# A change to a kernel

A Trainium2 kernel in Tile. Each change is traced through the code before it is run; then its result is given, and at the end why.

## The inputs

From the reference program:

~~~python
D_MODEL = 1024
BATCH = 1
SEQ = 256
DEPTH = 2
N_A_LAYERS = DEPTH // 2
N_B_LAYERS = DEPTH - N_A_LAYERS
POOL_WINDOWS = (2, 4, 8, 16)
N_POOL_GROUPS = len(POOL_WINDOWS)
POOL_GROUP = D_MODEL // N_POOL_GROUPS
HEAD_DIM = 64
N_HEADS = D_MODEL // HEAD_DIM
MOBA_BLOCK = 256
MOBA_TOPK = 3
Q_BLOCK = 128
NUM_BUCKETS = 32
MAX_DISTANCE = 128
D_FF = -(-8 * D_MODEL // (3 * 256)) * 256
EPS = 1e-6
DEPTH_2 = 1
CTX_LEN = 256
GRID_W = 64
HG_HEADS = 4
HG_DK = 128
HG_DV = 128
HG_KEY_WIDTH = HG_HEADS * HG_DK
HG_WIDTH = HG_HEADS * HG_DV
HG_CHUNK = 16
CM_CHUNK = 128
CM_GROUPS = 4
CM_WIDTH = 512
CM_GROUP_DIM = CM_WIDTH // CM_GROUPS
ROWS_PER_CHUNK = CM_CHUNK // GRID_W
SPLIT_IDX = (HG_KEY_WIDTH, 2 * HG_KEY_WIDTH, 3 * HG_KEY_WIDTH, 3 * HG_KEY_WIDTH + HG_WIDTH,
             3 * HG_KEY_WIDTH + 2 * HG_WIDTH, 3 * HG_KEY_WIDTH + 2 * HG_WIDTH + 2 * CM_WIDTH)
D_IN = 3 * HG_KEY_WIDTH + 2 * HG_WIDTH + 2 * CM_WIDTH + 2 * D_MODEL
N_EXPERTS = 64
TOP_K = 8
def setup_inputs(seed=0):
    out = dict(first_inputs(seed))
    for name, value in second_inputs(seed + 1).items():
        if name != "x":
            out[name + "_2"] = value
    return out
def setup_inputs(seed=0):
    import zlib
    import numpy as np
    out = dict(_drawn_inputs(seed))
    spreads = {}
    factors = {'ctx_2': 4.952,
     'c_ctx_2': 5.013,
     'g_post_ffn_2': 4.032,
     'lb_logits_2': 6.733,
     'g_hgrn_out_2': 2.775,
     'cm_ln_b_2': 5.651}
    for name, (base, spread) in spreads.items():
        noise = np.random.default_rng([zlib.crc32(name.encode()), seed]).standard_normal(out[name].shape)
        drawn = base * np.exp(spread * noise) if base else spread * noise
        out[name] = jnp.asarray(drawn.astype(out[name].dtype))
    for name, factor in factors.items():
        out[name] = (out[name] * factor).astype(out[name].dtype)
    return out
~~~

## The kernel

This version passes the check below. Parts that the changes do not touch are left out, as marked.

~~~python
from contextlib import ExitStack
import numpy as np
import concourse.bass as bass
import concourse.tile as tile
from concourse import mybir
from concourse.bass import ds
F32 = mybir.dt.float32
F32R = mybir.dt.float32r
BF = mybir.dt.bfloat16
I32 = mybir.dt.int32
AF = mybir.ActivationFunctionType
ALU = mybir.AluOpType
AX = mybir.AxisListType
# ... lines 14 to 16 left out
D = 1024
T = 256
NF = 22
TAIL = 2
EPS = 1e-6
BIG = 1.0e30
N_EX = 64
# ... lines 24 to 30 stand in the diff
NUNIT = len(UNITS)
def column_plan():
    count = {k: UNITS.count(k) * ROOM[k][0] for k in "HMS"}
    assert sum(count.values()) == N_EX - NFIX and 2 * UNITS[:NFIX // 2].count("F") == NFIX
    at = {"H": 0, "M": count["H"], "S": count["H"] + count["M"]}
    cols, first = [], []
    for k in UNITS[NFIX // 2:]:
        first.append(len(cols))
        for _ in range(ROOM[k][0]):
            cols.extend((at[k], s) for s in range(0, ROOM[k][1], 64))
            at[k] += 1
    return cols, first, count["H"], count["H"] + count["M"]
# ... lines 43 to 47 left out
def weight_plan():
    plan = []
    def ffn(l):
        for fb in range(NF):
            plan.extend([("gate", l, fb), ("up", l, fb)])
            if 0 <= fb - 1 < NF - TAIL:
                plan.append(("down", l, fb - 1))
            if l == 1 and fb in CTX_AT:
                plan.append(CTX_UNITS[CTX_AT.index(fb)])
        plan.extend(("down", l, f) for f in range(NF - TAIL, NF))
# ... lines 58 to 62 left out
    for n, k in (("ff", 4), ("fb", 4), ("hq", 4), ("hi", 4), ("cv", 4), ("cu", 4), ("hg", 4), ("ga", 8), ("gb", 8)):
        plan.extend((n, b) for b in range(k))
    for b in range(4):
        plan.extend([("wa", b), ("wb", b)])
    plan.extend(("out", b) for b in range(8))
    return plan
PLAN = weight_plan()
# ... lines 70 to 76 stand in the diff
F0_SPLITS = (None, None, 0)
POOL_SPLITS = (0, None, 1)
O_SPLITS = (None, None, 0)
O_TAIL = 2
AH2 = 1
FIRST = (3, 3)
DOWN_AHEAD = (0, 1)
# ... lines 84 to 88 left out
LO_PARTS = "vvvvvvvvvvvvvvvgvgvgvgvgvgvgvgvgvgvgvgvgvgvgvgvgvgvgvvvvvvvv"
# ... lines 90 to 92 left out
class Stream:
# ... lines 94 to 104 left out
    def splits(self, upto):
        nc = self.K.nc
        while self.ns <= min(upto, len(PLAN) - 1):
# ... lines 108 to 113 left out
            eng = self.lo or (nc.vector if late < 0 or LO_PARTS[late] == "v" else nc.gpsimd)
            eng.tensor_tensor(l, t, h, op=ALU.subtract)
            self.split[self.ns] = (h, l)
            self.ns += 1
    def get(self, spec, ahead=None):
        assert PLAN[self.nu] == spec, (PLAN[self.nu], spec)
        self.splits(self.nu + (self.ahead if ahead is None else ahead))
# ... lines 121 to 123 left out
class Kern:
    def __init__(self, tc, A, dbg=None):
        self.tc, self.nc, self.A, self.dbg = tc, tc.nc, A, dbg
    def dump(self, name, ap):
        if self.dbg is not None and name in self.dbg:
            self.nc.sync.dma_start(out=self.A["dbg_" + name], in_=ap)
    def psw(self, shape=(128, 512)):
        return self.ps.tile(list(shape), F32, tag="w", bufs=2, name="pw")
    def pst(self, shape=(128, 512)):
        return self.ps.tile(list(shape), F32, tag="t", bufs=2, name="pt")
    def psa(self, shape=(128, 512)):
        return self.ps.tile(list(shape), F32, tag="acc", bufs=4, name="pa")
    def small(self, shape, tag, bufs, dt=F32):
        return self.per.tile(list(shape), dt, tag=tag, bufs=bufs, name=tag)
# ... lines 138 to 152 left out
    def new_ss(self):
        return [self.small([128, 2], "ss", 8) for _ in range(2)]
    def share(self, ss, n):
        self.nc.vector.tensor_scalar(ss[:, 0:1], ss[:, 0:1], 1.0 / n, EPS, op0=ALU.mult, op1=ALU.add)
    def rstd(self, ss, n, shared=False):
        if not shared:
            self.share(ss, n)
        return self.root(ss[:, 1:2], ss[:, 0:1], n)
    def root(self, v, b, n):
# ... lines 162 to 164 left out
        nc.vector.reciprocal(r, r)
        return r
    def newton_rsqrt(self, v, y, t):
        V, P = self.nc.vector, self.nc.gpsimd
        V.tensor_scalar(t.bitcast(I32), v.bitcast(I32), 1, None, op0=ALU.logical_shift_right)
        V.tensor_scalar(y.bitcast(I32), t.bitcast(I32), -1, 0x5F3759DF, op0=ALU.mult, op1=ALU.add)
        for _ in range(3):
# ... lines 172 to 175 left out
    def scaled(self, src, r, g, h, sh=None, eng=None):
        nc = self.nc
        sl = slice(512 * h, 512 * h + 512)
        hx = self.small([128, 512], "hx", 3)
        nc.vector.scalar_tensor_tensor(hx, src[:, sl], r, g[:, sl], op0=ALU.mult, op1=ALU.mult)
        if sh is not None:
            (eng or nc.vector).tensor_tensor(hx, hx, sh[:, sl], op=ALU.add)
# ... lines 183 to 190 left out
    def t4_parts(self, pt, c, h, dst):
# ... lines 192 to 194 left out
        self.nc.vector.tensor_tensor(lo[o], pt, hi[o], op=ALU.subtract)
    def fm(self, out, w, act, nk=8, off=0):
        wh, wl = w
        ah, al = act
        for p, (a, b) in enumerate(((wh, ah), (wl, ah), (wh, al))):
# ... lines 200 to 203 left out
    def tm(self, out, act, k, c, w, lo, n, first, last):
        wh, wl = w
        ah, al = act
        cs = slice(128 * c, 128 * c + 128)
        for p, (a, b) in enumerate(((ah, wh), (ah, wl), (al, wh))):
            self.nc.tensor.matmul(out, a[:, k, cs], b[:, lo:lo + n], start=(first and p == 0), stop=(last and p == 2))
    def rows_product(self, nm, act, n_units, tail=TAIL):
        acc = [[self.psa() for _ in range(2)] for _ in range(2)]
        head, at, ws = n_units - tail, [0], {}
# ... lines 213 to 229 left out
    def boundary(self, rest, res, sums, root, half, hT, fills, ahead=1):
        self.ws.lo = self.nc.gpsimd
# ... lines 232 to 234 left out
        def parts(c, h):
            self.t4_parts(pt[c, h], c, h, hT)
# ... lines 237 to 256 left out
        parts(0, 0)
# ... lines 258 to 261 left out
        parts(0, 1)
# ... lines 263 to 268 left out
        self.ws.lo = None
        self.late = [lambda r=r: self.ada_post(*r) for r in late if r is not None]
    def boundary_early(self, rest, res, sums, root, half, hT, fills, splits):
# ... lines 272 to 278 left out
        self.ws.lo = self.nc.gpsimd
# ... lines 280 to 288 left out
        def fill(nb, h):
            if h == 0:
                ps[nb] = self.psa()
            post = self.ada_half(nb, ps[nb], h)
            if h == 1:
                posts.append(lambda: self.ada_post(*post))
# ... lines 295 to 310 left out
        self.ws.lo = None
# ... lines 312 to 329 left out
    def run(self):
        tc, nc, A = self.tc, self.nc, self.A
        with ExitStack() as ctx:
            ctx.enter_context(tc.manual_schedule())
            self.per = per = ctx.enter_context(tc.tile_pool(name="per", bufs=1))
# ... lines 335 to 347 left out
            with ExitStack() as ws_ctx:
# ... lines 349 to 357 left out
                self.ep = ctx.enter_context(tc.tile_pool(name="ep", bufs=1, side="right", reuse_waits="tile"))
# ... lines 359 to 366 left out
        self.sc = self.small([128, 8, 32], "sc", 1)
# ... lines 368 to 371 left out
    def ada_load(self, nb, tile):
        nc, A = self.nc, self.A
        two = lambda src: bass.AP(tensor=src.tensor, offset=src.offset, ap=[[0, 2], [1, 512]])
        at = 32 * (nb % 2)
        mo = self.adv[at:at + 2, 0]
        nc.sync.dma_start(out=mo, in_=two(A["b_ada"][:, 512 * nb:512 * nb + 512]))
        g = {1: "g_pre_mix", 2: "g_post_mix", 4: "g_pre_ffn", 5: "g_post_ffn"}.get(nb // 2)
        gt = None
        if g:
            gt = self.adv[at:at + 2, 1]
            nc.sync.dma_start(out=gt, in_=two(A[g][:, 512 * (nb % 2):512 * (nb % 2) + 512]))
        ts = []
        def half():
            t = tile()
            nc.sync.dma_start(out=t, in_=A["ada"][2 * nb + len(ts)].rearrange("p k n -> p (k n)"))
            ts.append(t)
# ... lines 388 to 395 left out
    def ada_half(self, nb, ps, h):
        ts, mo, gt = self.ada_land[nb]
        for g in range(4):
            self.nc.tensor.matmul(ps[32 * g:32 * g + 32, :], self.sc[:, 4 * h + g, :],
                                  ts[h][:, 512 * g:512 * g + 512], start=(h == 0), stop=(h == 1))
        return nb, ps, mo, gt
    def ada_post(self, nb, ps, mo, gt):
# ... lines 403 to 406 left out
        if gt is not None:
# ... lines 408 to 413 left out
    def lower_bounds(self, p):
# ... lines 415 to 419 left out
        def work():
# ... lines 421 to 423 left out
            nc.vector.tensor_tensor(l0, l0, m, op=ALU.subtract)
            nc.vector.tensor_tensor(l1, l1, m, op=ALU.subtract)
            nc.scalar.activation(l, l, AF.Exp)
            nc.vector.tensor_tensor(m, l0, l1, op=ALU.add)
            nc.vector.reciprocal(m, m)
# ... lines 429 to 453 left out
    def pool_mixer(self, p):
# ... lines 455 to 459 left out
        for _ in range(NWARM):
            nc.tensor.matmul(ps[:, 0:256], z[:, 0:128], z[:, 0:256], start=True, stop=True)
        hs = [slice(512 * e, 512 * e + 512) for e in range(2)]
        g = self.small([128, 1024], "grow", 3)
        pm = p.tile([128, 4, 384], F32, tag="bias", name="pm")
        def gains(e):
            src = A["norm_mixer"]
            nc.sync.dma_start(out=g[:, hs[e]], in_=bass.AP(tensor=src.tensor, offset=src.offset + 512 * e, ap=[[0, 128], [1, 512]]))
        for c in range(2):
            for sl in hs:
# ... lines 470 to 475 left out
        sc = self.row(A["pool_scale"], 0, 1024, nc.sync)
# ... lines 477 to 485 left out
        def gained(c, e):
            nc.vector.tensor_tensor(h[:, c, hs[e]], x[:, c, hs[e]], g[:, hs[e]], op=ALU.mult)
        r = []
        for c in range(2):
            self.squares(x[:, c, :], ss[c])
            r.append(self.rstd(ss[c], 1024))
# ... lines 492 to 501 left out
        for i in range(4):
            nc.vector.tensor_tensor(pw[:, i], pw[:, i], sc[:, None, 256 * i:256 * i + 256].to_broadcast([128, 2, 256]), op=ALU.mult)
# ... lines 504 to 506 left out
        for b in range(8):
            ps = self.psw([128, 256])
# ... lines 509 to 512 left out
        nc.scalar.activation(self.sc[:, :, 0:2], self.cc, AF.Silu)
# ... lines 514 to 525 left out
        self.dump("x_pool", self.x)
    def ffn(self, l, inside):
# ... lines 528 to 531 left out
        for fb in range(NF):
            ps = self.psw()
# ... lines 534 to 541 left out
            if fb == 1:
                acc.extend([self.psa() for _ in range(2)] for _ in range(2))
            if 0 <= fb - 1 < NF - TAIL:
# ... lines 545 to 550 left out
        self.ws.lo = self.nc.gpsimd
        ws = [self.ws.get(("down", l, f), NF - f + DOWN_AHEAD[l]) for f in range(NF - TAIL, NF)]
        early = ((0, 0), (0, 1), (1, 0))[:FIRST[l]]
        for c, nb in early:
            for f, w in zip(range(NF - TAIL, NF - 1), ws):
                down(f, c, nb, w)
        def rest(c, nb):
            if (c, nb) not in early:
                for f, w in zip(range(NF - TAIL, NF - 1), ws):
                    down(f, c, nb, w)
            down(NF - 1, c, nb, ws[-1])
            return acc[c][nb]
# ... lines 563 to 571 stand in the diff
        nc.scalar.copy(ah[:, 0, :], a)
        nc.gpsimd.tensor_tensor(al[:, 0, :], a, ah[:, 0, :], op=ALU.subtract)
        return ah, al
    def first_ffn(self, p):
        inside = {fb: [] for fb in range(NF)}
        def ada(nb):
            def go():
# ... lines 579 to 591 left out
        inside[1].append(work)
        inside[2].append(store)
        for i, fb in enumerate((6, 9, 12, 15)):
            inside[fb].append(lambda i=i: load_bias(i))
        slots = [0, 1, 3, 4, 7, 10, 13, 14, 16, 17, 18, 19, 20, 21]
        for nb in range(1, 8):
            a, b = slots[2 * nb - 2:2 * nb]
            inside[a].append(load(nb))
            inside[b].append(lambda nb=nb: half[nb]())
            if nb < 6:
                inside[b + 2].append(ada(nb))
        inside[2].append(self.lbt[0])
        inside[3].append(self.lbt[1])
        inside[19].append(rows)
        inside[20].append(rows2)
# ... lines 607 to 610 left out
        self.dump("x_ffn0", self.x)
    def bias_table(self, p):
        nc, A = self.nc, self.A
        oh = p.tile([32, 384], F32, tag="oh", name="oh")
        rb = p.tile([32, 16], F32, tag="rb", name="rb")
        ng = p.tile([16, 384], F32, tag="ng", name="ng")
        nc.gpsimd.dma_start(out=oh, in_=A["bucket"])
# ... lines 618 to 620 left out
        def work():
            ps = self.pst([16, 384])
            nc.tensor.matmul(ps, rb, oh, start=True, stop=True)
# ... lines 624 to 633 left out
    def attention(self, p):
# ... lines 635 to 639 left out
        hq = tuple(p.tile([128, 8, 256], F32R, tag="hq", bufs=2, name="hq") for _ in range(2))
        hx = {}
        for b in range(8):
            ps = self.psw([128, 256])
# ... lines 644 to 652 left out
        qT = [p.tile([128, 8, 256], F32, tag="qT", bufs=2, name="qT") for _ in range(2)]
        nc.gpsimd.memset(qT[0][64:128], 0.0)
        nc.gpsimd.memset(qT[1][0:64], 0.0)
        acc = [[self.psa() for _ in range(2)] for _ in range(2)]
# ... lines 657 to 664 left out
        self.dump("kT", kT)
        self.dump("v", v)
# ... lines 667 to 669 left out
        def queries(b):
            ps = self.psw([128, 256])
# ... lines 672 to 674 left out
        def scores(hp):
            S[hp] = [self.psa([128, 384]) for _ in range(2)]
# ... lines 677 to 680 left out
        def largest(hp):
# ... lines 682 to 688 left out
            for c, sl, n in halves:
                nc.vector.reduce_max(mx[hp][:, c, :], s[hp][:, :, sl], axis=AX.X)
# ... lines 691 to 696 left out
        def divide(hp):
            t, m = s[hp], sm[hp]
            nc.vector.reciprocal(m, m)
            for c, sl, n in halves:
                nc.vector.tensor_tensor(t[:, :, sl], t[:, :, sl], m[:, c, :, None].to_broadcast([128, 2, n]),
                                        op=ALU.mult)
        def turn(hp):
            pts[hp] = []
            for e in range(2):
                pp = (self.psw, self.pst)[e]([128, 384])
# ... lines 707 to 710 left out
                pts[hp].append(t)
        def values(hp):
# ... lines 713 to 719 left out
            nc.vector.tensor_tensor(oT[1][:, hp, :], po, oT[0][:, hp, :], op=ALU.subtract)
        parts = {"e": exps, "s": scores, "l": largest, "d": divide, "v": values, "t": turn}
        late = {"e": 2, "s": 1, "l": 1, "d": 2, "v": 3, "t": 2}
        step = None
        self.ws.lo = nc.gpsimd
        for i in range(11):
            for f in "eqdslvt":
# ... lines 727 to 736 left out
                elif 0 <= i - late[f] < 8:
                    parts[f](i - late[f])
        while step():
            pass
# ... lines 741 to 744 left out
        self.dump("x_attn", self.x)
    def second_ffn(self, p):
# ... lines 747 to 828 left out
        def states():
            self.S = self.per.tile([128, 2, 4, 128], F32, tag="acc8", name="S")
            for d in range(2):
                ps = self.psw([128, 4, 128])
                for h in range(4):
                    hs = slice(128 * h, 128 * h + 128)
# ... lines 835 to 880 left out
    def tile8(self, shape, dt=F32):
        return self.ep.tile(list(shape), dt, tag="ex", bufs=NEX, name="ex")
# ... lines 883 to 888 left out
    def mixer(self):
# ... lines 890 to 976 left out
        side = branches()
# ... lines 978 to 1025 left out
        for nm in ("ga", "gb"):
# ... lines 1027 to 1031 left out
            for b in range(8):
                ps = self.psw([128, 256])
# ... lines 1034 to 1040 left out
        while "done" not in state:
            step()
        bmT, aT = state["done"]
        self.post_rows = GP1, sh2, G2
        self.yT = yT = self.hT()
        for b in range(8):
# ... lines 1047 to 1050 left out
            ps = self.psa() if b in (1, 3, 5) else self.psw()
# ... lines 1052 to 1059 left out
            nc.gpsimd.tensor_tensor(yT[1][:, b, :], y1, yT[0][:, b, :], op=ALU.subtract)
# ... lines 1061 to 1065 left out
    def gelu2(self, z, dst=None):
        nc = self.nc
        t = self.scratch()[:, 0:z.shape[-1]]
        dst = t if dst is None else dst
# ... lines 1070 to 1075 left out
    def hgrn(self, kf, qT, vt, cs):
# ... lines 1077 to 1079 left out
        for _ in range(2):
            t = self.tile8([128, 2, 4, 256])
            nc.gpsimd.memset(t, 0.0)
            kq.append((t[:, 0], t[:, 1]))
# ... lines 1084 to 1092 left out
        for d in range(2):
# ... lines 1094 to 1108 left out
            def near():
                K, Q = pair()
                nc.vector.tensor_tensor(blk(Q, 16), blk(b, 16), blk(b, 16)[:, :, mid:mid + 1].to_broadcast([128, 64, 16]),
                                        op=ALU.subtract)
# ... lines 1113 to 1117 left out
            def level(L):
                v = lambda t: flat(t).rearrange("p (m two l) -> p m two l", two=2, l=L)
                M = 512 // L
                lst = L - 1 if d == 0 else 0
                tot = v(b)[:, :, src, lst:lst + 1].to_broadcast([128, M, L])
                K, Q = pair()
                Ks, Qt = v(K)[:, :, src, :], v(Q)[:, :, tgt, :]
                nc.vector.tensor_tensor(Ks, tot, v(b)[:, :, src, :], op=ALU.subtract)
# ... lines 1126 to 1131 left out
            def prod(KQ, m):
                K, Q = KQ
                for c in range(2):
# ... lines 1135 to 1138 left out
                    nc.vector.copy_predicated(at[:, c, :, sl],
                                              m[:, None, :].to_broadcast([128, 4, 128]).bitcast(I32), ps)
# ... lines 1141 to 1148 left out
            yield
            for i, L in enumerate((16, 32, 64, 128)):
                cur = level(L)
                yield
# ... lines 1153 to 1157 left out
            yield
            across(prev)
            yield
            if po is None:
                po = [self.psa() for _ in range(2)]
            for c in range(2):
                sl = slice(128 * c, 128 * c + 128)
                for h in range(4):
                    hs = slice(128 * h, 128 * h + 128)
                    terms = [(at[:, c, h, sl], vt[:, c, hs]), (e1[:, h, sl], self.S[:, d, h, :])]
                    if c == tgt:
                        terms.append((at[:, src, h, sl], vt[:, src, hs]))
                    for j, (l, r) in enumerate(terms):
                        nc.tensor.matmul(po[c][:, hs], l, r, start=first[c],
                                         stop=(d == 1 and h == 3 and j == len(terms) - 1), skip_group_check=True)
                        first[c] = False
            yield
        return po
    def post(self, ctx, ws_ctx):
        nc, x = self.nc, self.x
        V = nc.vector
# ... lines 1179 to 1181 left out
        yg = self.yg
# ... lines 1183 to 1185 left out
        while step():
            pass
        self.warm(AF.Sqrt)
        self.h2 = h2 = self.per.tile([128, 2, 2, 1024], F32R, tag="h16", name="h2")
# ... lines 1190 to 1192 left out
        self.br, self.tri8 = tmp[:, 0:64], tmp[:, 64:128].rearrange("p (a b) -> p a b", a=8)
        lg = tmp[:, 128:256].rearrange("p (c e) -> p c e", c=2)
        br = self.A["b_router"]
        nc.gpsimd.dma_start(out=self.br, in_=bass.AP(tensor=br.tensor, offset=0, ap=[[0, 128], [1, 64]]))
        nc.gpsimd.dma_start(out=self.tri8, in_=self.A["tri8"])
# ... lines 1198 to 1202 left out
        hs = [slice(512 * h, 512 * h + 512) for h in range(2)]
        def gain(c, nb, acc):
            V.tensor_tensor(yg[:, c, hs[nb]], acc, GP1[:, hs[nb]], op=ALU.mult)
        def sums(c, h, r):
            sl = hs[h]
            V.scalar_tensor_tensor(x[:, c, sl], yg[:, c, sl], r, x[:, c, sl], op0=ALU.mult, op1=ALU.add)
        def gains(c, h, eng):
            sl = hs[h]
            eng.tensor_tensor(yg[:, c, sl], x[:, c, sl], G2[:, sl], op=ALU.mult)
        def resid(c, h, r, eng):
            sums(c, h, r)
            gains(c, h, eng)
        def sqx(c, h):
            self.square(x[:, c, hs[h]], sx[c][:, h:h + 1])
# ... lines 1217 to 1226 stand in the diff
                pts[c, h] = self.pst([128, 4, 128])
                for k in range(4):
                    nc.tensor.transpose(pts[c, h][:, k, :], yg[:, c, 512 * h + 128 * k:512 * h + 128 * k + 128], self.ident)
        def copies(c, *eng):
            for h in range(2):
                o = h2T[:, 4 * h:4 * h + 4, 128 * c:128 * c + 128]
                eng[h](o, pts[c, h])
# ... lines 1234 to 1245 left out
        acc.append(first(1, 1))
# ... lines 1247 to 1257 left out
        self.eq = ctx.enter_context(self.tc.tile_pool(name="eq", bufs=1, side="left", reuse_waits="tile"))
        self.ep2 = ctx.enter_context(self.tc.tile_pool(name="ep2", bufs=1, side="left", reuse_waits="tile"))
        self.h2T = h2T = self.eq.tile([128, 8, 256], F32, tag="xg", bufs=1, name="h2T")
        self.loads(3 + NEX - 4 + NEX2)
        self.lg, pl = lg, self.psa([128, 2, 64])
        def logits(c):
            for k in range(8):
                nc.tensor.matmul(pl[:, c, :], h2T[:, k, 128 * c:128 * c + 128], wrt[:, k, :], start=(k == 0), stop=(k == 7))
        def scores(c):
            nc.scalar.activation(lg[:, c, :], pl[:, c, :], AF.Sigmoid)
# ... lines 1268 to 1275 left out
        self.shared = self.shared_products()
        self.fill(GU_AT[0])
        for h in range(2):
            second(1, h, r1)
        flip(1)
        copies(1, nc.scalar.copy, nc.scalar.copy)
        choose = self.choices()
# ... lines 1283 to 1293 stand in the diff
        nc = self.nc
# ... lines 1295 to 1307 stand in the diff
            sg = sel[:, c, :].rearrange("p (g e) -> p g e", e=8)
            for i in range(8):
                V.max(m8[:, c, i, :], sg[:, i, :])
            V.tensor_tensor(gs[:, c, :], m8[:, c, :, 0], m8[:, c, :, 1], op=ALU.add)
            V.max(top[:, c, :], gs[:, c, :])
            V.tensor_copy(g8[:, c, 0:4], top[:, c, 0:4])
            V.match_replace(gn[:, c, :], g8[:, c, :], gs[:, c, :], -3.0e38)
            V.tensor_tensor(gn[:, c, :], gn[:, c, :], gs[:, c, :], op=ALU.is_equal)
            V.copy_predicated(sg, gn[:, c, :, None].to_broadcast([128, 8, 8]).bitcast(I32),
                              self.low[:, :, None].to_broadcast([128, 8, 8]))
# ... lines 1318 to 1327 stand in the diff
        pp = self.pst([128, 2, 64])
# ... lines 1329 to 1346 stand in the diff
    def shared_expert(self):
# ... lines 1348 to 1357 stand in the diff
        for c in range(2):
            pt = self.pst([128, 2, 128])
            for f in range(2):
                nc.tensor.transpose(pt[:, f, :], act[c][:, 128 * f:128 * f + 128], self.ident)
            aT.append(keep[:, 256 * c:256 * c + 256].rearrange("p (f t) -> p f t", f=2))
            nc.scalar.copy(aT[c], pt)
        self.acc = [[self.psa() for nb in range(2)] for c in range(2)]
        def down(c, nb):
            for f in range(2):
                nc.tensor.matmul(self.acc[c][nb], aT[c][:, f, :], w[2][:, 1024 * f + 512 * nb:1024 * f + 512 * nb + 512],
                                 start=False, stop=(f == 1), skip_group_check=True)
        self.down = down
        yield
    def placement(self):
        nc, M, ei = self.nc, self.M, self.ei
        V = nc.vector
        tmp = _Arena(self.small([128, 512], "hx", 3))
        t = lambda n: tmp.tile([64, n])
        idx, given, key0 = ei[:, 0:1], ei[:, 2:3], ei[:, 3:4]
        ranks, bases = self.at[0:64, 0:NCOL], self.at[0:64, 64:64 + NCOL]
        n = N_EX - NFIX
        pc = self.pst([64, n + 1])
        for c in range(2):
            nc.tensor.matmul(pc[:, 0:n], self.ones[:, 0:64], M[:, c, 0:n], start=(c == 0), stop=(c == 1))
        for c in range(2):
            nc.tensor.matmul(pc[:, n:n + 1], M[:, c, :], self.ones[:, 0:1], start=(c == 0), stop=(c == 1))
        keys, key, rank, cnt = t(n), t(1), t(1), t(1)
        V.scalar_tensor_tensor(keys, pc[:, 0:n], float(N_EX), self.iota[0:64, 0:n], op0=ALU.mult, op1=ALU.subtract)
        V.scalar_tensor_tensor(key, pc[:, n:n + 1], float(N_EX), key0, op0=ALU.mult, op1=ALU.add)
        V.tensor_scalar(keys, keys, key, None, op0=ALU.is_gt)
        V.reduce_sum(rank, keys, axis=AX.X)
        V.tensor_copy(cnt, pc[:, n:n + 1])
        oe, ob = t(NCOL), t(NCOL)
        V.tensor_scalar(oe, ranks, rank, None, op0=ALU.is_equal)
        V.tensor_tensor(ob, oe, bases, op=ALU.mult)
        yield
# ... lines 1394 to 1400 left out
        V.tensor_tensor(less, less, given, op=ALU.mult)
        V.scalar_tensor_tensor(room, room, -64.0, less, op0=ALU.add, op1=ALU.add)
        V.tensor_tensor(cnt, cnt, room, op=ALU.add)
        self.val = self.small([64, 8], "val", 1)
        V.tensor_scalar(self.val[:, 0:4], self.iota[0:64, 0:4], float(CAP), cnt, op0=ALU.mult, op1=ALU.is_lt)
        V.tensor_scalar(room, room, 1000.0, None, op0=ALU.add)
        V.tensor_scalar(self.val[:, 4:8], self.iota[0:64, 0:4], -float(CAP), room, op0=ALU.mult, op1=ALU.add)
        yield
        self.slotp = self.small([128, 2, NCOL], "slotp", 1)
        self.Wp = self.small([128, 2, NCOL], "Wp", 1)
        yield from self.columns(oe, ob, 0.0, self.slotp, self.Wp, tmp.tile([64, 2, 128]))
    def columns(self, oe, ob, off, slots, W, tt):
        nc = self.nc
        for src, dst in ((self.slot, slots), (self.W, W)):
# ... lines 1415 to 1418 left out
            yield
            px = self.pst(dst.shape)
            for c in range(2):
                nc.tensor.matmul(px[:, c, :], tt[:, c, :], oe, start=True, stop=(dst is W))
                if dst is slots:
                    nc.tensor.matmul(px[:, c, :], self.ones[0:64, :], ob, start=False, stop=True)
            if dst is slots:
# ... lines 1426 to 1428 left out
            yield
    def overflow(self):
        nc, ei, val = self.nc, self.ei, self.val
        tmp = _Arena(self.small([128, 512], "hx", 3))
        t = lambda tag, shape: tmp.tile(list(shape))
        ne = t("ne", (64, 1))
        nc.vector.reduce_sum(ne, val[:, 0:4], axis=AX.X)
        yield
        po = self.pst([64, 1])
        nc.tensor.matmul(po, self.upper[0:64, 0:64], ne, start=True, stop=True)
        oh = t("ohl", (64, 4, NLIST))
        rk = t("rkl", (64, 1))
        for b in range(4):
            nc.vector.tensor_scalar(rk, po, float(b), None, op0=ALU.add)
            nc.vector.tensor_scalar(oh[:, b, :], self.iota[0:64, 0:NLIST], rk, val[:, b:b + 1],
                                    op0=ALU.is_equal, op1=ALU.mult)
        yield
        pe = self.pst([1, NLIST + 1])
        for b in range(4):
            nc.tensor.matmul(pe[:, 0:NLIST], ei[:, 0:1], oh[:, b, :], start=(b == 0), stop=(b == 3))
# ... lines 1449 to 1453 left out
        nc.vector.tensor_tensor(oe, oh[:, 0, :], oh[:, 1, :], op=ALU.add)
        nc.vector.tensor_scalar(ob, oh[:, 0, :], val[:, 4:5], None, op0=ALU.mult)
        for b in range(1, 4):
            if b > 1:
                nc.vector.tensor_tensor(oe, oe, oh[:, b, :], op=ALU.add)
            nc.vector.scalar_tensor_tensor(ob, oh[:, b, :], val[:, 4 + b:5 + b], ob, op0=ALU.mult, op1=ALU.add)
        self.slotx = self.small([128, 2, NLIST], "slotx", 1)
        self.Wx = self.small([128, 2, NLIST], "Wx", 1)
        yield from self.columns(oe, ob, -1000.0, self.slotx, self.Wx, t("tt", (64, 2, 128)))
    def load_unit(self, n):
        u = n - NFIX // 2
        if u < 0:
            idx = [N_EX - NFIX + 2 * n + e for e in range(2)]
        else:
            idx = self.entry(self.plan, FIRST_COL[u], ROOM[UNITS[n]][0])
        self.ex[n] = [[] for _ in idx]
        yield from self.load_experts(idx, self.ex[n])
    def load_experts(self, idx, ws):
        src = self.A["ex"]
        for i in range(3):
            for e, x in enumerate(idx):
# ... lines 1475 to 1477 left out
                ws[e].append(w)
                yield 1
    def entry(self, li, lo, n):
        return [self.nc.values_load(li[0:1, lo + j:lo + j + 1] if isinstance(lo, int) else li[0:1, ds(lo + j, 1)],
                                    engines=[ET.SP], min_val=0, max_val=N_EX - 1) for j in range(n)]
    def tiles(self):
        for i in range(3):
            if i == 2:
                for n in range(DOWN_AT):
                    yield from self.load_unit(n)
                self.wsh.append(self.tile_ex())
            self.nc.sync.dma_start(out=self.wsh[i], in_=self.A["exs"][:, 2048 * i:2048 * i + 2048])
            yield 1
        for n in range(DOWN_AT, NUNIT):
            yield from self.load_unit(n)
    def loads(self, upto):
        if self.nload == 0:
            self.feed = self.tiles()
        while self.nload < upto:
            self.nload += 1
            if next(self.feed, 0) == 0:
                break
    def experts(self):
# ... lines 1501 to 1505 left out
        def onehot(units, iota=self.iota):
            oh = self.small([128, 2, 256], "hx", 3, F32R)
            ow = pair[turn[0] % 2]
            turn[0] += 1
            for j, (slot, W) in enumerate(units):
                n = slot.shape[-1]
                shape = [128, 2, n, 128 // n]
# ... lines 1513 to 1520 stand in the diff
            for k0 in range(0, 8, 2):
                ps = self.pst([128, 2, 256])
                for j in range(2):
                    k = k0 + j
                    for i in range(4):
                        nc.tensor.matmul(ps[:, j, 0:m], self.h2[:, i // 2, i % 2, 128 * k:128 * k + 128],
                                         oh[:, i % 2, 0:m],
# ... lines 1528 to 1532 left out
            return xg, ow
        def front(ws, xg, j, inside={}):
            r, o = 128 // len(ws), 128 * j
            gu = self.psw()
            for k in range(8):
                for f in inside.get(k, ()):
                    f()
# ... lines 1540 to 1548 stand in the diff
            r = 128 // len(ws)
            for c, nb in ((0, 0), (0, 1), (1, 0)):
                scatter(c, nb)
            pt = self.pst([128, 2, 128])
            for f in range(2):
                nc.tensor.transpose(pt[:, f, :], act[:, 128 * f:128 * f + 128], self.ident)
            aT = self.small([128, 2, 128], "al", TAIL + 1)
            nc.scalar.copy(aT, pt)
            pt = self.pst([128, 256])
            for c in range(2):
                nc.tensor.transpose(pt[:, 128 * c:128 * c + 128], ow[:, c, 128 * j:128 * j + 128], self.ident)
            scatter(1, 1)
            sw = self.small([128, 1], "sw", 2)
            oT = self.small([128, 2, 128], "ah", TAIL + 1, F32R)
            nc.vector.reduce_sum(sw, pt, axis=AX.X)
# ... lines 1564 to 1566 left out
            for nb in range(2):
                y = self.psw()
                for f in range(2):
                    for e, w in enumerate(ws):
# ... lines 1571 to 1575 left out
                nc.vector.scalar_tensor_tensor(yl[:, sl], y, sw, yh[:, sl], op0=ALU.mult, op1=ALU.subtract)
            return oT, yh, yl
        def scatter(oT, *y, start=False):
            def go(c, nb, parts=(0, 1)):
                sl = slice(512 * nb, 512 * nb + 512)
                for i in parts:
# ... lines 1582 to 1590 left out
        def columns(n, given):
            u = n - NFIX // 2
            if u < 0:
                sl = slice(N_EX - NFIX + 2 * n, N_EX - NFIX + 2 * n + 2)
                return given[:, :, sl], self.W[:, :, sl]
            sl = slice(FIRST_COL[u], (FIRST_COL + [NCOL])[u + 1])
            return self.slotp[:, :, sl], self.Wp[:, :, sl]
        def two(n, given=None):
            return [columns(n + j, self.slot if given is None else given) for j in range(2)]
# ... lines 1600 to 1615 stand in the diff
            if n % 2 == 1 and n + 1 < NUNIT:
                oh = onehot(two(n + 1))
            pend = scatter(*(back(ws, act, grp[1], n % 2, pend) if n else back(ws, act, grp[1], 0)), start=(n == 0))
            next(side, None)
            if n == 0:
                next(side)
            if n == DOWN_AT:
                done += 1
# ... lines 1624 to 1627 left out
            self.loads(done + NEX + NEX2 + 12)
        all4(pend)
        n = nc.values_load(self.li[0:1, NLIST:NLIST + 1], min_val=0, max_val=NLIST - 1)
        with tc.For_i(0, n, 2) as i:
            ws = [[], []]
            for _ in self.load_experts(self.entry(self.li, i, 2), ws):
                pass
            grp = gather(*onehot([(self.slotx[:, :, ds(i, 2)], self.Wx[:, :, ds(i, 2)])]), 1)
# ... lines 1636 to 1658 left out
class _Arena:
    def __init__(self, t):
        self.t, self.at = t, 0
    def tile(self, shape):
        n = int(np.prod(shape[1:]))
        v = self.t[0:shape[0], self.at:self.at + n]
        self.at += n
        assert self.at <= self.t.shape[-1]
        if len(shape) > 2:
            names = "abcd"[:len(shape) - 1]
            v = v.rearrange("p (%s) -> p %s" % (" ".join(names), " ".join(names)),
                            **{k: int(d) for k, d in zip(names, shape[1:])})
        return v
def _prepare(I):
# ... lines 1673 to 1678 left out
    gu, dn = I["w_gate_up"], I["w_down"]
# ... lines 1680 to 1682 left out
    def unit(s):
        k = s[0]
        if k == "gate":
            return fmblk(gu[s[1]], s[2])
        if k == "up":
            return fmblk(gu[s[1]], NF + s[2])
# ... lines 1689 to 1706 left out
        if k in ("wa", "wb"):
            w = I["w_branch_a_2" if k == "wa" else "w_branch_b_2"][0]
            return np.concatenate([fmblk(w, 2 * s[1]), fmblk(w, 2 * s[1] + 1)], axis=1)
# ... lines 1710 to 1717 left out
    A["ex"] = n2(np.concatenate([
        I["w_expert_gu_2"][0].reshape(N_EX, 8, 128, 512).transpose(0, 2, 1, 3).reshape(N_EX, 128, 4096),
        I["w_expert_down_2"][0].reshape(N_EX, 2, 128, 1024).transpose(0, 2, 1, 3).reshape(N_EX, 128, 2048)], axis=2))
    A["exs"] = n2(np.concatenate([sgu.reshape(8, 128, 512).transpose(1, 0, 2).reshape(128, 4096),
                                  sdn.reshape(2, 128, 1024).transpose(1, 0, 2).reshape(128, 2048)], axis=1))
# ... lines 1723 to 1737 left out
    A["cst"] = n2(np.concatenate([np.eye(128), upper, np.ones((128, 128)), iota, np.full((128, 1), -BIG)], axis=1))
    A["lower"] = n2(upper.T)
    pm = np.zeros((256, 4, 256), np.float64)
    for g, win in enumerate((2, 4, 8, 16)):
# ... lines 1742 to 1745 left out
    A["poolm"] = n2(np.concatenate([pm[0:128], pm[128:256, :, 128:256]], axis=2))
# ... lines 1747 to 1750 left out
    oh = np.zeros((32, 384), f32)
    for m in range(127, 383):
        oh[bucket[m], m] = 1.0
    A["bucket"] = oh
# ... lines 1755 to 1760 left out
    for d in range(2):
# ... lines 1762 to 1764 left out
        for i, L in enumerate((16, 32, 64)):
            mc[:, 3 + 4 * d + i] = same(2 * L) & ~same(L) & le
    wsp = I["w_spatial_2"][0].transpose(2, 0, 1).reshape(128, 512)
    A["mcst"] = n2(np.concatenate([mc.reshape(128, 1280), wsp, np.broadcast_to(I["g_hgrn_out_2"][0], (128, 128))], axis=1))
    tri8 = np.zeros((128, 8, 8), f32)
    tri8[:] = (np.arange(8)[None, :] < np.arange(8)[:, None])[None]
    A["tri8"] = tri8
    ei = np.ones((64, 4), f32)
    ei[:, 0] = np.arange(64)
    ei[:, 2] = ei[:, 0] < N_EX - NFIX
    ei[:, 3] = -ei[:, 0] - 1.0e6 * (1.0 - ei[:, 2])
    at = np.zeros((128, 128), f32)
    at[:, 0:NCOL] = [r for r, _ in COLS]
    at[:, 64:64 + NCOL] = [-s for _, s in COLS]
    A["colat"] = at
    A["eidx"] = ei
    return A
def kernel(**inputs):
# ... lines 1783 to 1789 stand in the diff
        Kern(tc, A).run()
    r = _run(nc, [arrays], core_ids=[0])
    return r.results[0]["out"].reshape(1, T, D)
~~~

## The check

Each version is built for the chip and then run in the instruction-level simulator with its race detector on. The run must end, and the outputs must be finite and agree with the reference within bounds. A version can fail by a data race, a semaphore race, a deadlock, NaN or inf, wrong values, a read of memory that it has not written, or a refusal by the build. The simulator fills memory that was never written with NaN and refuses most reads of bytes that still belong to an earlier tile. Tile gives a tile its slot at its first write; tiles of one tag take their slots in the order in which the code first writes them, while other ready work may be reordered; a deadlock over slots is found when the kernel is built. The race detector takes semaphore waits and drains, with what follows from them, as order. Queue order serves between TensorE's matmuls and transposes, except in the row-tile case below; on another engine it does not order a compute instruction's write after an earlier compute instruction's read, whatever the distance. It also counts as data races, when nothing orders them, two engines on one PSUM bank and 32-partition quadrant, reads included; two matmuls from different row tiles of one tiling mode into one bank and quadrant; and two Pool instructions in which different Q7 cores both read or both write the same 16 partitions, the cores being counted from each operand's start partition. A wait on an engine's compute instruction covers its earlier compute instructions. Most reads of SBUF or PSUM bytes last written under another tensor's name are refused, padding included.

## Change 1, to the kernel above

~~~diff
--- before.py
+++ after.py
@@ -24,7 +24,7 @@
 CAP = 64
 NLIST = 32
 NEX = 11
-NEX2 = 6
+NEX2 = 8
 NFIX = 8
 UNITS = "FFFFSSMHMSMMHMSMMHMSMMMHSMMM"
 ROOM = {"F": (2, 64), "H": (1, 128), "M": (2, 64), "S": (4, 32)}
@@ -70,7 +70,7 @@
 GB_LOADS = (0, 0, 1, 1, 1, 3, 2, 2)
 MERGE_LOADS = (2, 3, 3, 3, 4, 4, 4, 5)
 OUT_LOADS = (5, 5, 6, 6)
-GU_AT = (4, 1, 2, 2)
+GU_AT = (3, 2, 5, 6)
 DOWN_AT = 9
 POOL_FILLS, O_FILLS = ((), ((0, 0),), ((0, 1),)), ((), ((9, 0), (9, 1)), ())
 F0_FILLS = (((6, 0), (6, 1)), ((7, 0), (7, 1)), ())
@@ -563,9 +563,9 @@
         return rest
     def swiglu(self, ps):
         nc = self.nc
-        sil = self.small([128, 256], "sil", 2)
+        sil = self.small([128, 256], "sil", 1)
         nc.scalar.activation(sil, ps[:, 0:256], AF.Silu)
-        a = self.small([128, 256], "a32", 2)
+        a = self.small([128, 256], "a32", 1)
         nc.vector.tensor_tensor(a, sil, ps[:, 256:512], op=ALU.mult)
         ah = self.small([128, 1, 256], "ah", TAIL + 1, F32R)
         al = self.small([128, 1, 256], "al", TAIL + 1, F32R)
@@ -1217,10 +1217,12 @@
         def second(c, h, r):
             sl = hs[h]
             V.scalar_tensor_tensor(yg[:, c, sl], yg[:, c, sl], r, sh2[:, sl], op0=ALU.mult, op1=ALU.add)
-        def parts(c):
+        def high(c):
             for sl in hs:
                 nc.scalar.copy(h2[:, 0, c, sl], yg[:, c, sl])
-                nc.gpsimd.tensor_tensor(h2[:, 1, c, sl], yg[:, c, sl], h2[:, 0, c, sl], op=ALU.subtract)
+        def low(c, h, eng):
+            sl = hs[h]
+            eng.tensor_tensor(h2[:, 1, c, sl], yg[:, c, sl], h2[:, 0, c, sl], op=ALU.subtract)
         pts = {}
         def flip(c):
             for h in range(2):
@@ -1283,11 +1285,15 @@
         choose(0)
         self.fill(GU_AT[1])
         logits(1)
-        parts(0)
+        high(0)
+        for h in range(2):
+            low(0, h, V)
         scores(1)
+        high(1)
+        low(1, 1, nc.gpsimd)
         self.warm(AF.Silu)
-        parts(1)
         choose(1)
+        low(1, 0, V)
         self.fill(GU_AT[2])
         self.dump("xl2", x)
     def choices(self):
@@ -1295,13 +1301,11 @@
         V = nc.vector
         tmp = _Arena(self.small([128, 1024], "grow", 3))
         t3 = lambda shape=(128, 2, 64): tmp.tile(list(shape))
-        br, tri8, lg = self.br, self.tri8, self.lg
+        br, lg = self.br, self.lg
         sel, m8, gs, g8, gn = t3(), t3((128, 2, 8, 8)), t3((128, 2, 8)), t3((128, 2, 8)), t3((128, 2, 8))
-        top, rep, wsum = t3((128, 2, 8)), t3(), t3((128, 2))
+        top, rep, self.wsum = t3((128, 2, 8)), t3(), t3((128, 2))
         self.slot1 = t3()
         self.M = M = self.small([128, 2, 64], "M", 1)
-        ws = self.small([128, 2, 2, 64], "sc", 1)
-        self.W, self.slot = W, _ = ws[:, 0], ws[:, 1]
         V.memset(g8[:, :, 4:8], -3.0e38)
         def go(c):
             V.tensor_tensor(sel[:, c, :], lg[:, c, :], br, op=ALU.add)
@@ -1318,10 +1322,6 @@
             V.max(top[:, c, :], sel[:, c, :])
             V.match_replace(rep[:, c, :], top[:, c, :], sel[:, c, :], -3.0e38)
             V.tensor_tensor(M[:, c, :], rep[:, c, :], sel[:, c, :], op=ALU.not_equal)
-            V.tensor_tensor(W[:, c, :], lg[:, c, :], M[:, c, :], op=ALU.mult)
-            V.reduce_sum(wsum[:, c:c + 1], W[:, c, :], axis=AX.X)
-            V.reciprocal(wsum[:, c:c + 1], wsum[:, c:c + 1])
-            V.tensor_scalar(W[:, c, :], W[:, c, :], wsum[:, c:c + 1], 2.5, op0=ALU.mult, op1=ALU.mult)
         return go
     def route(self):
         nc, M = self.nc, self.M
@@ -1329,18 +1329,26 @@
         nc.tensor.matmul(pp[:, 0, :], self.upper, M[:, 0, :], start=True, stop=True)
         nc.tensor.matmul(pp[:, 1, :], self.ones, M[:, 0, :], start=True, stop=False)
         nc.tensor.matmul(pp[:, 1, :], self.upper, M[:, 1, :], start=False, stop=True)
-        for _ in self.shared:
-            pass
         nc.vector.scalar_tensor_tensor(self.slot1, pp, 1.0, M, op0=ALU.add, op1=ALU.mult)
-        self.dump("W", self.W)
+    def weights(self):
+        nc, M, lg, wsum = self.nc, self.M, self.lg, self.wsum
+        ws = self.small([128, 2, 2, 64], "sc", 1)
+        W, slot = ws[:, 0], ws[:, 1]
+        nc.vector.tensor_tensor(W, lg, M, op=ALU.mult)
+        nc.vector.reduce_sum(wsum, W, axis=AX.X)
+        nc.vector.reciprocal(wsum, wsum)
+        nc.vector.scalar_tensor_tensor(W, W, 2.5, wsum[:, :, None].to_broadcast([128, 2, 64]),
+                                       op0=ALU.mult, op1=ALU.mult)
+        nc.vector.tensor_scalar(slot, self.slot1, -1.0, None, op0=ALU.add)
+        self.dump("W", W)
+        self.W, self.slot = W, slot
     def fill(self, n):
         for _ in range(n):
             next(self.shared)
     def shared_products(self):
-        self.gu = []
-        for c in range(2):
-            self.gu.append(self.psw())
-            for k in range(8):
+        self.gu = [self.psw() for _ in range(2)]
+        for k in range(8):
+            for c in range(2):
                 self.nc.tensor.matmul(self.gu[c], self.h2T[:, k, 128 * c:128 * c + 128],
                                       self.wsh[k // 4][:, 512 * (k % 4):512 * (k % 4) + 512], start=(k == 0), stop=(k == 7))
                 yield
@@ -1348,10 +1356,10 @@
         nc, w, gu = self.nc, self.wsh, self.gu
         sil, act, aT = [], [], []
         for c in range(2):
-            sil.append(self.small([128, 256], "sil", 2))
+            sil.append(self.small([128, 256], ("sil", "ah")[c], (1, TAIL + 1)[c]))
             nc.scalar.activation(sil[c], gu[c][:, 0:256], AF.Silu)
         for c in range(2):
-            act.append(self.small([128, 256], "a32", 2))
+            act.append(self.small([128, 256], ("a32", "al")[c], (1, TAIL + 1)[c]))
             nc.vector.tensor_tensor(act[c], sil[c], gu[c][:, 256:512], op=ALU.mult)
         yield
         keep = self.small([128, 1024], "grow", 3)
@@ -1513,8 +1521,14 @@
                 view = lambda t: t[:, :, 128 * j:128 * j + 128].rearrange("p c (n s) -> p c n s", n=n)
                 nc.vector.tensor_tensor(view(oh), iota[:, None, None, 0:128 // n].to_broadcast(shape),
                                         slot[:, :, :, None].to_broadcast(shape), op=ALU.is_equal)
-                nc.gpsimd.tensor_tensor(view(ow), view(oh), W[:, :, :, None].to_broadcast(shape), op=ALU.mult)
+                if W is not None:
+                    nc.gpsimd.tensor_tensor(view(ow), view(oh), W[:, :, :, None].to_broadcast(shape), op=ALU.mult)
             return oh, ow
+        def weighted(oh, ow, units):
+            for j, (_, W) in enumerate(units):
+                n = W.shape[-1]
+                view = lambda t: t[:, :, 128 * j:128 * j + 128].rearrange("p c (n s) -> p c n s", n=n)
+                nc.gpsimd.tensor_tensor(view(ow), view(oh), W[:, :, :, None].to_broadcast([128, 2, n, 128 // n]), op=ALU.mult)
         def gather(oh, ow, n):
             xg = q.tile([128, 8, 256], F32, tag="xg", bufs=1, name="xg")
             m = 128 * n
@@ -1540,9 +1554,9 @@
                 for e, w in enumerate(ws):
                     nc.tensor.matmul(gu[r * e:r * e + r, :], xg[:, k, o + r * e:o + r * e + r],
                                      w[k // 4][:, 512 * (k % 4):512 * (k % 4) + 512], start=(k == 0), stop=(k == 7))
-            sil = self.small([128, 256], "sil", 2)
+            sil = self.small([128, 256], "sil", 1)
             nc.scalar.activation(sil, gu[:, 0:256], AF.Silu)
-            act = self.small([128, 256], "a32", 2)
+            act = self.small([128, 256], "a32", 1)
             nc.vector.tensor_tensor(act, sil, gu[:, 256:512], op=ALU.mult)
             return act
         def back(ws, act, ow, j, scatter=lambda c, nb: None):
@@ -1600,16 +1614,20 @@
         def sides():
             yield from self.placement()
             yield from self.overflow()
-        side = sides()
-        oh, done = onehot(two(0, self.slot1), self.iota1), 2
-        nc.vector.tensor_scalar(self.slot, self.slot1, -1.0, None, op0=ALU.add)
-        self.shared = self.shared_expert()
-        next(self.shared)
+        side, done = sides(), 2
+        given = [self.slot1[:, :, N_EX - NFIX + 2 * n:][:, :, 0:2] for n in range(2)]
+        oh = onehot([(t, None) for t in given], self.iota1)
+        self.fill(GU_AT[3])
         for n in range(NUNIT):
             ws = self.ex.pop(n)
             done += 3 * len(ws)
             if n % 2 == 0:
                 grp = gather(*oh, 2)
+            if n == 0:
+                self.weights()
+                weighted(*oh, two(0))
+                self.shared = self.shared_expert()
+                next(self.shared)
             act = front(ws, grp[0], n % 2, {} if n else {1: [lambda: next(self.shared)], 3: [lambda: next(side)],
                                                            6: [lambda: next(side)]})
             next(side, None)
@@ -1783,7 +1801,7 @@
     import concourse.bacc as _bacc
     from concourse.bass_utils import run_bass_kernel_spmd as _run
     arrays = _prepare({k: np.asarray(v) for k, v in inputs.items()})
-    nc = _bacc.Bacc("TRN2", target_bir_lowering=False, num_devices=1)
+    nc = _bacc.Bacc("TRN2", target_bir_lowering=False, num_devices=1, dynamic_dma_scratch_size=2048)
     A = {n: nc.dram_tensor(n, a.shape, mybir.dt.from_np(a.dtype), kind="ExternalInput").ap() for n, a in arrays.items()}
     A["out"] = nc.dram_tensor("out", (T, D), F32, kind="ExternalOutput").ap()
     with tile.TileContext(nc) as tc:
~~~

### Trace

**1. The hunks.**
- a. `NEX2` 6 to 8: more expert tiles, probably in pool `ep2`; enters `self.loads(...)`.
- b. `GU_AT` becomes (3, 2, 5, 6): counts for `fill`.
- c. `swiglu`: tags `sil` and `a32` go from 2 slots to 1.
- d. `parts` splits into `high` (ScalarE) and `low` (engine given), writing `h2` (F32R).
- e. `post`: new call order; three of four `low` calls move to VectorE.
- f. `choices`: `wsum` kept on `self`; the `sc` tile and the weight arithmetic leave.
- g. `route`: the drain of `self.shared` leaves; new `weights` takes tag `sc`.
- h. `shared_products`: both `psw` tiles (tag `w`, 2 slots) taken first, loop order k then c.
- i. `shared_expert`: `sil[1]` on tag `ah`, `act[1]` on tag `al`.
- j. `onehot` may skip `ow`; new `weighted` on GpSimd.
- k. `front`: `sil`, `a32` one slot.
- l. `experts`: `given`, `fill(GU_AT[3])`, `weights`, `weighted`, `shared_expert` after the first `gather`.
- m. `dynamic_dma_scratch_size=2048`.

**2. Do the fills cover the generator?** `shared_products` yields once after each matmul: 8 × 2 = 16 yields. The printed calls are `fill(GU_AT[0])`, `[1]`, `[2]` in `post` and `[3]` in `experts`: 3 + 2 + 5 + 6 = 16. The sixteenth `next` issues k=7, c=1 with `stop` and returns at the yield, so no StopIteration. The old `GU_AT[3]` = 2 had a user somewhere. The diff shows no removed `fill(GU_AT[3])`, so either the entry was unused or a call stands in omitted lines (1268 to 1275, 1501 to 1505). A second call would overrun at 22 nexts. No printed line holds one, and the drain in `route` covered the old remainder.

**3. Does the new loop order read `h2T` too early?** The order of matmuls is now: next 1 (k=0,c=0), next 2 (k=0,c=1), next 3 (k=1,c=0). The printed sequence in `post` is:
- `self.h2T = h2T = self.eq.tile([128, 8, 256], F32, tag="xg", bufs=1, name="h2T")`
- `self.shared = self.shared_products()`
- `self.fill(GU_AT[0])`
- `second(1, h, r1)` for both h, `flip(1)`, `copies(1, nc.scalar.copy, nc.scalar.copy)`

`copies(c)` writes `h2T[:, 4*h:4*h+4, 128*c:128*c+128]`. Columns 128 to 255 are thus written by `copies(1)`. That call follows `flip(1)`, which transposes `yg[:, 1, ...]`, finished only by `second(1, h, r1)`. An earlier `copies(1)` cannot exist usefully, since `pts[1, h]` is first set in `flip(1)`.

With `GU_AT[0]` = 3, next 2 issues `matmul(self.gu[1], self.h2T[:, 0, 128:256], self.wsh[0][:, 0:512], start=True)`. In the old order the first 4 nexts were c=0, k=0..3, all in columns 0 to 127, and c=1 began at next 9, after `copies(1)`. Now a c=1 read is traced before its writer.

**4. Could the ordering be rescued?** Dependencies come from the order of tracing: the matmul is a read, and `copies(1)` is a later write that must wait for it. So the matmul runs first on every schedule. `h2T` is a fresh tile in the fresh pool `eq`, opened just above; its slot is granted at `copies(0)` (in omitted lines, needed by the old first fill). Under the name `h2T`, bytes `[:, 0, 128:256]` have no writer at that time. They hold either nothing or data from the tiles of the weight-stream pool that occupied the left side earlier. The read is refused as unwritten or foreign data.

**5. Is the loop header read correctly?** The added lines are `self.gu = [self.psw() for _ in range(2)]`, `for k in range(8):`, then nested `for c in range(2):`. The removed lines are `self.gu = []`, the outer `for c` with its `append` and the inner `for k`. The inner index is c, and the matmul line keeps `128 * c:128 * c + 128`. Step 3 stands.

**6. PSUM slots.** Tag `w` has two slots; both are held from the first fill until the Silu and multiply in `shared_expert`. Between them the printed code uses `pst` (`flip`, `route`, `gather`) and `psa` (`pl`). The next `psw` is in `front` at n=0, after `next(self.shared)` has issued both readers of `gu`. The two groups sit in separate tiles, hence separate banks, so the interleaved `start` flags do not clear each other's bits; the Trainium skill, "PSUM — Partial Sum Buffer", limits that clearing to the output's bank. No slot cycle.

**7. One slot for `sil` and `a32`.** In `swiglu`, `sil` is read by the multiply and `a` by the copy and subtract within the same call. The next call's write waits only on those. In `shared_expert`, `act[0]` holds the single `a32` slot until the transposes after the yield, which run at k=1 of `front` n=0; `front` writes its own `act` after k=7. `front`'s `act` is read by the transposes in `back` of the same n, before the next `front`. No cycle. `sil[1]` on `ah` and `act[1]` on `al` are 1024 bytes per partition, equal to the other tiles of these tags, with `bufs` 3 in both; their readers precede `back`'s first use.

**8. `weights` and its readers.** `W` and `slot` are written in `weights` at n=0. `weighted(*oh, two(0))` evaluates `self.slot` and `self.W` after that. `given` for n=0 is `slot1[:, :, 56:58]`, for n=1 `58:60`, equal to `columns`' slices. `ow` is written by `weighted` before `back` transposes it. `placement` reads `W` and `slot` only through `side`, first advanced inside `front`. `wsum` and `slot1` live in a `grow` tile (3 slots); `keep` takes a `grow` slot after `weights`, later than before. `lg` is read later than before; its backing `tmp` is defined in omitted lines. The formula `(W·2.5)·(1/wsum)` matches the old one.

**9. `low` on VectorE.** The output is F32R with both inputs in SBUF from partition 0; `t4_parts` has the same subtract into F32R, though with `pt` in PSUM, and an engine write, unlike a DMA cast, needs no special queue. `high(c)` precedes each `low(c, ·)`, and all four quarters of `h2[:, 1]` are written before `gather`.

**10. Space.** Two more expert tiles of 2048 fp32 cost 16 KiB per partition. The scratch shrinks from 16 KiB to 2 KiB if the default is the carve-out in the Trainium skill, "SBUF — State Buffer", freeing 14 KiB, and `sil` and `a32` free 1 KiB each: 16 KiB in all, an even balance. The total cannot be formed from the printed lines. The smaller ring serves GpSimd DMAs such as `br` and `tri8`, of 128 rows each; the Trainium skill does not say how the simulator treats that.

**11. Weighing.** The read of `h2T[:, 0, 128:256]` at the second `next` of `fill(GU_AT[0])` is certain on every schedule and precedes its writer `copies(1)`. A build refusal over space or a generator overrun would come earlier but rests on omitted lines, and the space balance is even. The forecast is a refused read of unwritten or foreign bytes in the first fill; should the read be let through, NaN or wrong values in `gu[1]` follow.

Verdict before the run: it reads memory that it has not written, or goes out of bounds (chance of passing: 5 in 100).

### Result

The version read memory that it had not written, or went out of bounds.

~~~text
RuntimeError: Attempt to read data for sbuf tensor h2T_8305 (id: 1167) accessed memory that's potentially conflicting with
  - wland_8132 (line 101, 
~~~

## Trying a fix

Step 3 found this fault: `h2T_8305` (id 1167) is the tile read at the second `next`, and `wland_8132` (line 101) the earlier owner in step 4; the message is cut there. The repair must hold c=1 products until `copies(1)` yet finish `wsh[0]` within eight nexts.

~~~diff
--- before.py
+++ after.py
@@ -1348,9 +1348,10 @@
     def shared_products(self):
         self.gu = [self.psw() for _ in range(2)]
-        for k in range(8):
-            for c in range(2):
-                self.nc.tensor.matmul(self.gu[c], self.h2T[:, k, 128 * c:128 * c + 128],
-                                      self.wsh[k // 4][:, 512 * (k % 4):512 * (k % 4) + 512], start=(k == 0), stop=(k == 7))
-                yield
+        n = GU_AT[0]
+        order = [(k, c) for c in range(2) for k in range(n)] + [(k, c) for k in range(n, 8) for c in range(2)]
+        for k, c in order:
+            self.nc.tensor.matmul(self.gu[c], self.h2T[:, k, 128 * c:128 * c + 128],
+                                  self.wsh[k // 4][:, 512 * (k % 4):512 * (k % 4) + 512], start=(k == 0), stop=(k == 7))
+            yield
     def shared_expert(self):
         nc, w, gu = self.nc, self.wsh, self.gu
~~~

The first fill now issues k=0..2 for c=0 only, so the first c=1 read follows `copies(1)`. The total stays 3 + 3 + 10 = 16, and all `wsh[0]` reads still end at the eighth `next`. Each bank sees k ascending, so its flags hold. The read fault should be gone; what remains is a fault it hid, such as the smaller DMA scratch or the later life of `lg`, both resting partly on left-out lines. Chance of passing: 83 in 100.

The patched version passed the check.

The run confirms that holding the c=1 products back until after `copies(1)` removes the refused read; the patched version was not run on a chip. The patch cures the fault and gives up strict k-by-k interleaving for k=0 to 2. "must hold ... yet finish `wsh[0]` within eight nexts": only the first half is required. No printed line or message demands the second, and no run tested it alone.

## Why change 1 failed

The deciding rule is the check's: most reads of bytes last written under another tensor's name are refused, this matmul's among them. Tile takes dependencies from the traced access history, so a writer traced later waits for the read and cannot supply it. Before the change, the first fill of 4 stayed at c=0.

A chip would be harmed as well (not run): `gu[1]` would open its accumulation with stale bytes in place of the k=0 activations of tokens 128 to 255.

The trace in hindsight. Step 3 decided it, and step 4 gave the form of the failure; the message confirms foreign bytes. Two side remarks were wrong, and neither touches the verdict. Step 8 says that `keep` takes its `grow` slot later than before, but in both versions it is taken after the first yield of `shared_expert`, at k=1 of the first `front`. Step 2 asserts that the old `GU_AT[3]` had a user, but the diff removes no such call, and a remaining `fill(GU_AT[3])` would have overrun the generator.

Step 4 rested on left-out lines for `copies(0)` and guessed the earlier owner of the bytes; step 10 assumed the default scratch size.

The patched run settles the other doubts. The patched version runs to its end, so neither step 2's generator overrun nor step 10's space refusal occurs. It differs from the failing version only in the order of these matmuls, so the slot counts of steps 6 and 7 pass in the build, and the late `weights` of step 8 and the smaller scratch pass in the simulator, which settles nothing about the chip.

To carry over. When the loop order or the counts of a generator that is advanced in counted portions change, list the slices that each portion reads and check that their writer is traced before that portion's call.
